# A change to a kernel

A Trainium2 kernel in raw Bass. Each change is traced through the code before it is run; then its result is given, and at the end why.

## The inputs

From the reference program:

~~~python
D_MODEL = 1024
BATCH = 1
SEQ = 512
DEPTH = 2
N_MIXERS = 2
HEAD_DIM = 64
V_DIM = 2 * HEAD_DIM
N_HEADS = D_MODEL // V_DIM
QK_WIDTH = N_HEADS * 2 * HEAD_DIM
V_WIDTH = N_HEADS * V_DIM
ROT_DIM = HEAD_DIM // 4
ROPE_THETA = 500000.0
Q_BLOCK = 128
CONV_WIDTH = 3
CONV_DIM = D_MODEL
D_FF = 4 * D_MODEL
EPS = 1e-6
N_ATTN = (DEPTH + 1) // 2
N_CONV = DEPTH // 2
N_A_LAYERS = DEPTH // 2
N_B_LAYERS = DEPTH - N_A_LAYERS
DN_ALPHA = (2 * DEPTH) ** 0.25
DN_BETA = (8 * DEPTH) ** -0.25
SSD_EXPAND = 2
SSD_D_INNER = SSD_EXPAND * D_MODEL
SSD_HEAD_DIM = 64
SSD_N_HEADS = SSD_D_INNER // SSD_HEAD_DIM
SSD_N_GROUPS = 8
SSD_HEADS_PER_GROUP = SSD_N_HEADS // SSD_N_GROUPS
SSD_D_STATE = 128
SSD_CONV = 4
SSD_CHUNK = 128
SSD_GN = SSD_N_GROUPS * SSD_D_STATE
SSD_CONV_DIM = SSD_D_INNER + 2 * SSD_GN
SSD_IN_DIM = 2 * SSD_D_INNER + 2 * SSD_GN + SSD_N_HEADS
SSD_DT_MIN = 0.001
SSD_DT_MAX = 0.1
MLA_N_HEADS = D_MODEL // 128
MLA_Q_RANK = 384
MLA_KV_RANK = 256
MLA_NOPE = 128
def setup_inputs(seed=0):
    out = dict(first_inputs(seed))
    for name, value in second_inputs(seed + 1).items():
        if name != "x":
            out[name + "_2"] = value
    return out
def setup_inputs(seed=0):
    import zlib
    import numpy as np
    out = dict(_drawn_inputs(seed))
    spreads = {}
    factors = {'attn_lambda_q2': 8.0,
     'norm_mlp_post': 3.092,
     'ssd_conv_b_2': 8.0,
     'ssd_D_2': 8.0,
     'ssd_norm_g_2': 8.0,
     'kv_norm_g_2': 8.0,
     'kv_up_k_2': 3.083,
     'q_down_proj_2': 2.676,
     'q_norm_g_2': 8.0,
     'q_up_proj_2': 2.731,
     'ffn_conv_b_2': 6.678}
    for name, (base, spread) in spreads.items():
        noise = np.random.default_rng([zlib.crc32(name.encode()), seed]).standard_normal(out[name].shape)
        drawn = base * np.exp(spread * noise) if base else spread * noise
        out[name] = __import__('jax').numpy.asarray(drawn.astype(out[name].dtype))
    for name, factor in factors.items():
        out[name] = (out[name] * factor).astype(out[name].dtype)
    return out
~~~

## The kernel

This version passes the check below. Parts that the changes do not touch are left out, as marked.

~~~python
import math
from contextlib import ExitStack, contextmanager
import numpy as np
import concourse.bass as bass
from concourse import mybir
F32 = mybir.dt.float32
F32R = mybir.dt.float32r
I32 = mybir.dt.int32
ACT = mybir.ActivationFunctionType
ALU = mybir.AluOpType
AX_X = mybir.AxisListType.X
P = 128
T = 512
TB = T // P
D = 1024
DT_ = D // P
HEADS = 8
NEG = -float(2 ** 100)
SEED = 8
# ... lines 20 to 26 left out
EPS = 1e-6
# ... lines 28 to 37 left out
FFN_HALVES = (10, 12)
MLA_NOPE, MLA_ROPE = 128, 64
# ... lines 40 to 62 left out
    def __init__(self, name, iters, slabs, ring):
        self.name, self.iters, self.slabs, self.ring = name, iters, slabs, ring
        self.first = None
# ... lines 66 to 70 left out
class Slab:
    def __init__(self, slot, k, width, source, use, freed):
        self.slot, self.k, self.width, self.source, self.use, self.freed = slot, k, width, source, use, freed
def loop(eng, n, start=0):
    return range(start, n)
SECTIONS = ("attention", "mlp 0", "conv", "mlp 1", "ssd", "ffn 0", "mla", "ffn 1")
def program(nc, a, out, sections=SECTIONS):
    ctx = ExitStack()
    V, NV = vector_columns()
    C, NC = constant_columns()
    def sb(name, shape, dt=F32):
        return ctx.enter_context(nc.sbuf_tensor(name, shape, dt))
    xT = sb("xT", [P, DT_, T])
    acc = sb("acc", [P, DT_, T])
# ... lines 85 to 88 left out
    hh = sb("hh", [P, DT_, T], F32R)
    hl = sb("hl", [P, DT_, T], F32R)
    bh = sb("bh", [P, 16, T], F32R)
    bl = sb("bl", [P, 16, T], F32R)
    vec = sb("vec", [P, NV])
# ... lines 94 to 96 left out
    positions = sb("positions", [64, T], I32)
    tmp = sb("tmp", [P, 6, T])
    cb = sb("cb", [P, 3, T])
# ... lines 100 to 103 left out
    ps = ctx.enter_context(nc.psum_tensor("ps", [P, 8, T], F32))
    ident, ones = con[:, C["ident"]:C["ident"] + P], con[:, C["ones"]:C["ones"] + P]
# ... lines 106 to 108 left out
    stat4, rstd4, half4 = sm[:, 0:4], sm[:, 4:8], sm[:, 8:12]
# ... lines 110 to 113 left out
    gather, gather2 = cb[:, 2, :], cb[:, 1, :]
    r_two, r_four, r_sum = fac[:, 0:4], fac[:, 4:8], fac[:, 8:12]
    lam2 = sm[:, 61:63]
    half_mean, shift_left, shift_sq, shift_scaled = (ln[:, 4 * k:4 * k + 4] for k in range(4))
    def new(name):
        return ctx.enter_context(nc.semaphore(name))
    class s:
# ... lines 121 to 125 left out
        sq_sum = new("sq_sum")
# ... lines 127 to 133 left out
        cross_stat = new("cross_stat")
        cross_var = new("cross_var")
        cross_rstd = new("cross_rstd")
        cross_bc = new("cross_bc")
        acc_sq = new("acc_sq")
        half_sum = new("half_sum")
# ... lines 140 to 146 stand in the diff
        var_done = new("var_done")
        rstd_done = new("rstd_done")
        diag_done = new("diag_done")
# ... lines 150 to 156 stand in the diff
        out_done = new("out_done")
        squared = new("squared")
# ... lines 159 to 167 left out
        conv_u = new("conv_u")
        conv_factor = new("conv_factor")
        b_scaled = new("b_scaled")
# ... lines 171 to 177 stand in the diff
        raw_done = new("raw_done")
        rot_done = new("rot_done")
        rope_done = new("rope_done")
        q_zero = new("q_zero")
        qk_hi = new("qk_hi")
        qk_lo = new("qk_lo")
        vt_done = new("vt_done")
        v_hi = new("v_hi")
        v_lo = new("v_lo")
# ... lines 187 to 271 left out
    def v(name, j=0):
        if isinstance(j, int):
            return vec[:, V[name] + j:V[name] + j + 1]
        return vec[:, bass.ds(j + V[name], 1)]
# ... lines 276 to 285 left out
    def stage(name, iters, slabs, ring=RING):
        stream.append(Stage(name, iters, slabs, ring))
        return stream[-1]
    def square_stage(name, w, m_tiles, per, kparts, col0=0, krow0=0):
        slabs = []
# ... lines 291 to 297 left out
    for section in sections:
# ... lines 299 to 308 left out
        elif section.startswith("mlp"):
            layer = int(section[-1])
# ... lines 311 to 314 left out
        elif section.startswith("ffn"):
            layer = int(section[-1])
# ... lines 317 to 351 left out
    slabs = []
    last_in, uses = [None] * RING, [0] * RING
    tables_read = None
    for st in stream:
        st.first = len(slabs)
        if st.name == "ssd out":
            tables_read = st.first
        for i in range(st.iters):
            for k, width, source in st.slabs:
                slot = min(range(st.ring), key=lambda x: -1 if last_in[x] is None else last_in[x])
                freed = last_in[slot]
                if slot == TABLES and tables_read is not None:
                    freed, tables_read = max(freed, tables_read), None
# ... lines 365 to 372 stand in the diff
                         slab.source).then_inc(s.landed[slab.slot], 16)
    class Split:
        def __init__(self):
            self.hi_next = self.lo_next = 0
        def hi(self, act, end):
            while self.hi_next < min(end, len(slabs)):
                slab = slabs[self.hi_next]
                act.wait_ge(s.landed[slab.slot], 16 * slab.use + 16)
                w = slice(0, slab.k * slab.width)
                act.activation(wh[:, slab.slot, w], stg[:, slab.slot, w], ACT.Copy).then_inc(s.hi_done, 1)
                self.hi_next += 1
        def lo(self, pool, end):
            while self.lo_next < min(end, len(slabs)):
                slab = slabs[self.lo_next]
                pool.wait_ge(s.hi_done, self.lo_next + 1)
                w = slice(0, slab.k * slab.width)
                pool.tensor_tensor(wl[:, slab.slot, w], stg[:, slab.slot, w], wh[:, slab.slot, w].bitcast(F32),
                                   ALU.subtract).then_inc(s.lo_done, 1)
                self.lo_next += 1
    split = Split()
# ... lines 393 to 400 left out
    def wait_product(eng, st, pos, i):
        eng.wait_ge(s.multiplied, st.at(pos, i) + 1)
# ... lines 403 to 406 left out
    def multiply(pe, st, pos, i, po, xh, xl, x0, col0=0, m=P, first=True, last=True, signal=True, ready=None):
        slab = slabs[st.at(pos, i)]
# ... lines 409 to 418 left out
    def multiply_together(pe, st, parts, i, h):
# ... lines 420 to 431 left out
    def tally(name, n):
        tallies[name] = tallies.get(name, 0) + n
        return tallies[name] - n
    class Dense:
        def __init__(self, st, xh, xl, parts, ready, kind, gather=None, from_parts=False, tail=0):
# ... lines 437 to 551 left out
            def low(n):
                lo_after(pool, self.st, (n % self.tiles + 1) * self.parts - 1, n // self.tiles)
# ... lines 554 to 602 left out
        def gpsimd(self, pool):
            if self.shift:
                return self.shifted_gpsimd(pool)
            lo_stage(pool, self.st)
# ... lines 607 to 620 left out
        def tensor(self, pe):
            for i in loop(pe, self.st.iters, int(self.norm)):
                for t in range(4):
                    pe.wait_ge(s.bank_free, 4 * i + (SEED + self.before + t - 3))
                    multiply(pe, self.st, t, i, ps[:, t, :], hh, hl, 0)
                    if self.norm and (i, t) == (3, 1):
                        self.h.stat(pe)
# ... lines 628 to 653 left out
        def gpsimd(self, pool):
            if self.norm:
                for j in range(DT_):
                    lo_after(pool, self.st, j % 4, 1 + j // 4)
                    self.h.add_up(pool, j)
            lo_stage(pool, self.st)
# ... lines 660 to 664 left out
    class Reduction:
# ... lines 666 to 668 left out
        def __init__(self, n, width, eps, bank, bank_in=7):
# ... lines 670 to 678 left out
        def square(self, act, j, src):
            act.wait_ge(s.stat_used, SEED + self.s0 + j - 1)
            act.activation(tmp[:, 4 + j % 2, :], src, ACT.Square).then_inc(s.stat_in, 1)
        def stat(self, pe, j):
            pe.wait_ge(s.stat_in, self.q0 + j + 1)
            src = tmp[:, 4 + j % 2, :]
            for b in range(TB):
                end = pe.matmul(ps[:, 7, b:b + 1], src[:, b * P:(b + 1) * P], ones[:, 0:1],
                                start=j == 0 and b == 0, stop=j == self.n - 1, skip_group_check=True)
            end.then_inc(s.stat_used, 1)
# ... lines 689 to 699 left out
        def tensor(self, pe):
            for j in range(self.n):
                self.stat(pe, j)
            self.spread(pe)
        def spread(self, pe):
            pe.wait_ge(s.diag_done, self.r + 1)
            pe.matmul(ps[:, self.bank, :], ones, diag[:], start=True, stop=True).then_inc(s.bc_done, 1)
# ... lines 707 to 717 left out
        def gpsimd(self, pool):
            pool.wait_ge(s.var_done, self.r + 1)
            pool.tensor_tensor(rstd4, stat4, half4, ALU.pow).then_inc(s.rstd_done, 1)
        def ready(self, eng):
            eng.wait_ge(s.bc_done, self.r + 1)
    class Deferred:
        def __init__(self, gain, layer):
            self.gain, self.layer = gain, layer
            self.h = tally("h", 2 * DT_)
            self.p0, self.a0 = tally("pre_sq", DT_), tally("pre_sum", DT_)
            self.s0 = tally("pre_stat", 1)
            self.f = tally("factor", 2)
        def square(self, act, j):
            if j > 1:
                act.wait_ge(s.pre_sum, self.a0 + j - 1)
            act.activation(tmp[:, 4 + j % 2, :], xT[:, j, :], ACT.Square).then_inc(s.pre_sq, 1)
        def add_up(self, pool, j):
            pool.wait_ge(s.pre_sq, self.p0 + j + 1)
            if j == 0:
                pool.tensor_copy(gather, tmp[:, 4, :]).then_inc(s.pre_sum, 1)
            else:
                pool.wait_ge(s.pre_sum, self.a0 + j)
                pool.tensor_tensor(gather, gather, tmp[:, 4 + j % 2, :], ALU.add).then_inc(s.pre_sum, 1)
        def stat(self, pe):
            pe.wait_ge(s.pre_sum, self.a0 + DT_)
            for b in range(TB):
                end = pe.matmul(ps[:, 7, b:b + 1], gather[:, b * P:(b + 1) * P], ones[:, 0:1],
                                start=b == 0, stop=True, skip_group_check=True)
            end.then_inc(s.pre_stat, 1)
        def vector(self, dve):
            dve.wait_ge(s.pre_stat, self.s0 + 1)
            dve.tensor_scalar(r_two, ps[:, 7, 0:4], 1.0 / D, EPS, ALU.mult, ALU.add).then_inc(s.factor_done, 1)
            dve.wait_ge(s.factor_done, self.f + 1)
            dve.scalar_tensor_tensor(r_four, r_two, EPS, r_two, ALU.mult, ALU.mult).then_inc(s.factor_done, 1)
        def wait_factor(self, eng):
            eng.wait_ge(s.factor_done, self.f + 2)
        def ready(self, pe, k):
            pe.wait_ge(s.h_lo, self.h + k + 1)
    class DeferredSpread:
        def __init__(self, gain, layer):
            self.gain, self.layer = gain, layer
            self.red = Reduction(2 * DT_, D, EPS, 7, bank_in=5)
            self.h = tally("h", 2 * DT_)
        def ready(self, pe, k):
            pe.wait_ge(s.h_lo, self.h + k + 1)
    class Plain:
        gain = None
        def __init__(self):
            self.h = tally("h", 2 * DT_)
# ... lines 767 to 801 stand in the diff
        STAT, SPREAD = (5, 9)
        def __init__(self, gain, layer, dense, then):
            self.gain, self.layer, self.dense, self.then = gain, layer, dense, then
# ... lines 805 to 815 left out
            self.m0, self.e0 = tally("tail_mm", d.tail), tally("tail_acc", n)
# ... lines 817 to 821 left out
        def tail_products(self, pe, half):
            d = self.dense
            st, cols = d.st, half_columns(half)
            for n in self.tail:
# ... lines 826 to 829 left out
                for q in range(d.parts):
                    pos = t * d.parts + q
                    slab = slabs[st.at(pos, i)]
# ... lines 833 to 850 left out
        def head_products(self, pe, half):
# ... lines 852 to 856 left out
            for j in range(DT_):
                pe.wait_ge(s.h_lo, self.then.h + half * DT_ + j + 1)
                for k, po in parts:
                    slab = slabs[k]
# ... lines 861 to 953 left out
        def low(self, eng, half, j):
            cols = half_columns(half)
            eng.wait_ge(s.h_hi, self.then.h + half * DT_ + j + 1)
            eng.tensor_tensor(hl[:, j, cols], self.source(j)[:, cols], hh[:, j, cols].bitcast(F32),
                              ALU.subtract).then_inc(s.h_lo, 1)
# ... lines 959 to 973 left out
        def done(self, eng, j, half=1):
# ... lines 975 to 977 left out
        def __init__(self, gain, layer, dense, then, factor=None):
            super().__init__(gain, layer, dense, then())
            self.factor = factor
            self.s1, self.v1, self.b1 = tally("cross_stat", 2), tally("cross_var", 2), tally("cross_bc", 2)
            self.n = tally("norm", 2 * DT_)
        def stat(self, pe, half):
            bank = self.bank[half, DT_ - 1]
            pe.wait_ge(s.sq_sum, self.a0 + self.number(half, DT_ - 1) + 1)
            for b in (2 * half, 2 * half + 1):
                end = pe.matmul(ps[:, bank, half * T // 2 + b:half * T // 2 + b + 1], gather[:, b * P:(b + 1) * P],
                                ones[:, 0:1], start=b == 2 * half, stop=True, skip_group_check=True)
            end.then_inc(s.cross_stat, 1)
        def spread(self, pe, half):
            bank = self.bank[half, DT_ - 1]
            pe.wait_ge(s.cross_rstd, self.r0 + half + 1)
            for b in (2 * half, 2 * half + 1):
                end = pe.transpose(ps[:, bank, b * P:(b + 1) * P], rstd4[:, b:b + 1].to_broadcast([P, P]), ident)
            end.then_inc(s.cross_bc, 1)
# ... lines 996 to 1030 left out
    class LayerCrossing(Crossing):
        squares = gather2
        def __init__(self, gain, bias, layer, dense, last=False):
            super().__init__(gain, layer, dense, None if last else Plain())
            self.bias = bias
            self.s1, self.v1, self.b1 = (dense.v0[x] + 1 for x in ("cross_stat", "cross_var", "cross_bc"))
            self.n, self.l0 = tally("norm", 4 * DT_), tally("ln_small", 6)
            self.f1 = dense.f0 + dense.full
            self.h = 0 if last else self.then.h
# ... lines 1040 to 1077 left out
        def low(self, eng, half, j):
            self.done(eng, j, half)
            super().low(eng, half, j)
# ... lines 1081 to 1095 left out
        def first(self, dve, half, j):
# ... lines 1097 to 1121 left out
    class DiffAttention:
        V_, K_, A_ = 8, 10, 11
# ... lines 1124 to 1126 left out
        def __init__(self, st, h):
            self.st, self.h = st, h
        def project(self, pe, h, c):
            multiply(pe, self.st, c, h, ps[:, 5 + c, :], hh, hl, 0)
# ... lines 1131 to 1148 left out
        def values(self, pe, h):
            pe.wait_ge(s.at_lo, 3 * h + 3)
            for b in range(TB):
                for kt in range(b + 1):
                    t, off = TRI[kt]
                    w = slice(off + (b - kt) * P, off + (b - kt + 1) * P)
                    k = slice(kt * P, (kt + 1) * P)
                    end = product(pe, ps[:, 4, b * P:(b + 1) * P], bh[:, self.A_ + t, w], bl[:, self.A_ + t, w],
                                  bh[:, self.V_, k], bl[:, self.V_, k], kt == 0, kt == b)
# ... lines 1158 to 1162 left out
        def turn_v(self, pe, h):
            pe.wait_ge(s.raw_done, 3 * h + 3)
            for b in range(TB):
# ... lines 1166 to 1192 stand in the diff
            body(0, False)
            for h in loop(pe, HEADS - 1, 1):
                body(h, True)
# ... lines 1196 to 1210 left out
        def raw(self, act, h, c):
            wait_product(act, self.st, c, h)
            act.activation(tmp[:, c, :], ps[:, 5 + c, :], ACT.Copy).then_inc(s.raw_done, 1)
            hi_after(act, self.st, c, h)
        def probs_hi(self, act, h):
            for b in range(3):
                act.wait_ge(s.at_done, 3 * h + b + 1)
                act.activation(bh[:, self.A_ + b, 0:TRI_W[b]], ps[:, b, 0:TRI_W[b]], ACT.Copy).then_inc(s.at_hi, 1)
        def out_squares(self, act, h):
            act.wait_ge(s.pv_done, h + 1)
            for b in range(TB):
                act.activation(tmp[:, 5, b * P:(b + 1) * P], ps[:, 4, b * P:(b + 1) * P], ACT.Square,
                               accum_out=oss[:, b:b + 1]).then_inc(s.o_sq, 1)
        def qk_hi(self, act, h):
            act.wait_ge(s.rope_done, 6 * h + 3)
            for c in range(2):
                rows = slice(64 * c, 64 * c + 64)
                act.activation(bh[rows, self.Q_[c], :], tmp[rows, 0, :], ACT.Copy).then_inc(s.qk_hi, 1)
            act.wait_ge(s.rope_done, 6 * h + 6)
# ... lines 1230 to 1236 stand in the diff
        def scalar(self, act):
            for c in range(3):
                self.raw(act, 0, c)
            self.qk_hi(act, 0)
            self.v_hi(act, 0)
            def body(h, before):
# ... lines 1243 to 1248 stand in the diff
                self.qk_hi(act, h + 1)
                self.raw(act, h + 1, 2)
                self.out_squares(act, h)
                self.v_hi(act, h + 1)
# ... lines 1253 to 1282 left out
        def probs_lo(self, dve, h):
            for b in range(3):
                dve.wait_ge(s.at_hi, 3 * h + b + 1)
                w = slice(0, TRI_W[b])
                dve.tensor_tensor(bl[:, self.A_ + b, w], ps[:, b, w], bh[:, self.A_ + b, w].bitcast(F32),
                                  ALU.subtract).then_inc(s.at_lo, 1)
        def out_norm(self, dve, h):
            dve.wait_ge(s.o_sq, 4 * h + 4)
            dve.tensor_scalar(ovar, oss, 1.0 / P, EPS, ALU.mult, ALU.add).then_inc(s.o_var, 1)
        def rope(self, dve, h, c):
            dve.wait_ge(s.rot_done, 2 * h + c + 1)
            dve.tensor_tensor(tmp[:, 3 + c, :], ps[:, 5 + c, :], self.sin, ALU.mult).then_inc(s.rope_done, 1)
            dve.tensor_tensor(tmp[:, c, :], tmp[:, c, :], self.cos, ALU.mult).then_inc(s.rope_done, 1)
            dve.wait_ge(s.rope_done, 6 * h + 3 * c + 2)
            dve.tensor_tensor(tmp[:, c, :], tmp[:, c, :], tmp[:, 3 + c, :], ALU.add).then_inc(s.rope_done, 1)
        def out_scaled(self, dve, h):
            dve.wait_ge(s.o_rstd, h + 1)
            dve.tensor_tensor(tmp[:, 5, :].rearrange("p (b e) -> p b e", b=TB),
                              ps[:, 4, :].rearrange("p (b e) -> p b e", b=TB),
                              orstd.rearrange("p (b a) -> p b a", a=1).to_broadcast([P, TB, P]),
                              ALU.mult).then_inc(s.o_norm, 1)
        def qk_lo(self, dve, h):
            for c in range(2):
                rows = slice(64 * c, 64 * c + 64)
                dve.wait_ge(s.qk_hi, 3 * h + c + 1)
                dve.tensor_tensor(bl[rows, self.Q_[c], :], tmp[rows, 0, :], bh[rows, self.Q_[c], :].bitcast(F32),
                                  ALU.subtract).then_inc(s.qk_lo, 1)
            dve.wait_ge(s.qk_hi, 3 * h + 3)
# ... lines 1311 to 1319 stand in the diff
                                     ALU.mult, ALU.subtract).then_inc(s.ot_lo, 1)
        def vector(self, dve):
            self.rope(dve, 0, 0)
            self.rope(dve, 0, 1)
            self.qk_lo(dve, 0)
            self.v_low(dve, 0)
            def body(h, before):
# ... lines 1327 to 1332 left out
                self.qk_lo(dve, h + 1)
# ... lines 1334 to 1341 left out
            self.probs_lo(dve, HEADS - 1)
            self.out_norm(dve, HEADS - 1)
# ... lines 1344 to 1349 stand in the diff
                    lo_after(pool, self.st, 2, h + 1)
                pool.wait_ge(s.o_var, h + 1)
                pool.tensor_tensor(orstd, ovar, half4, ALU.pow).then_inc(s.o_rstd, 1)
        def ready(self, pe, k):
            pe.wait_ge(s.ot_lo, SEED + k + 1)
    class ShortConv:
        r, r_squared = cb[:, 0, :], cb[:, 1, :]
        def __init__(self, st, h):
            self.st, self.h = st, h
            self.hid = hidden_before[0]
            hidden_before[0] += DT_
# ... lines 1361 to 1375 left out
        def scalar(self, act):
            for i in loop(act, 4):
                for u in range(2):
                    if i == 0 and u == 0:
                        self.h.red.ready(act)
                        act.activation(self.r, ps[:, 7, :], ACT.Copy).then_inc(s.conv_factor, 1)
                        act.activation(self.r_squared, ps[:, 7, :], ACT.Square).then_inc(s.conv_factor, 1)
                    act.wait_ge(s.conv_u, 2 * i + (SEED + u + 1))
                    act.activation(tmp[:, 3 * u + 2, :], tmp[:, 3 * u + 1, :], ACT.Copy,
                                   scale=v("conv_w", 16 + 2 * i + u)).then_inc(s.conv_scaled, 1)
# ... lines 1386 to 1415 left out
        def gpsimd(self, pool):
            self.h.red.gpsimd(pool)
            lo_stage(pool, self.st)
    class GatedUp:
        def __init__(self, st, layer, tile0, h):
            self.fresh = tile0 == 0
            self.st, self.w0, self.b0, self.h = st, layer * 3 * 2 * FFN_T + tile0, layer * 2 * FFN_T + tile0, h
            self.before = tally("ffn_bank", 4 * st.iters)
            self.n = tally("ffn_tiles", 2 * st.iters)
            self.hid = hidden_before[0]
            hidden_before[0] += 2 * st.iters
# ... lines 1427 to 1432 left out
        def tensor(self, pe):
            for i in loop(pe, self.st.iters, int(self.fresh)):
                for t in range(4):
                    pe.wait_ge(s.conv_read, 4 * i + (SEED + self.before + t - 3))
                    multiply(pe, self.st, t, i, ps[:, t, :], hh, hl, 0)
        def scalar(self, act):
            for i in loop(act, self.st.iters):
                for u in range(2):
                    act.wait_ge(s.hid_lo, 2 * i + (self.hid + u - 1))
                    for n in range(2):
                        wait_product(act, self.st, 2 * u + n, i)
                        act.activation(tmp[:, 3 * u + n, :], ps[:, 2 * u + n, :], ACT.Identity,
                                       bias=v("ffn_b", 2 * i + (self.b0 + n * FFN_T + u)),
                                       scale=self.taps(n, 2, i, u)).then_inc(s.ffn_scaled, 1)
# ... lines 1447 to 1470 left out
        def gpsimd(self, pool):
            lo_stage(pool, self.st)
    class Latents:
# ... lines 1474 to 1476 left out
        def __init__(self, st, h):
            self.st, self.h = st, h
            self.kv = Reduction(2, KV_RANK, EPS, 6)
            self.q = Reduction(3, Q_RANK, EPS, 6)
# ... lines 1481 to 1490 left out
        def scalar(self, act):
# ... lines 1492 to 1499 left out
            for j in range(3):
                act.wait_ge(s.kvq_copied, 4 + j)
                self.q.square(act, j, acc[:, 3 + j, :])
            wait_product(act, self.st, 5, 0)
            for n, (t, put) in enumerate(zip(self.TILES, self.PUT)):
                act.wait_ge(s.kvq_norm, n + 1)
                act.activation(hh[:, put, :], acc[:, t, :], ACT.Copy).then_inc(s.kvq_hi, 1)
            act.activation(hh[64:P, 5, :], acc[64:P, 3, :], ACT.Copy, scale=0.0).then_inc(s.kr_zero, 1)
            act.activation(hl[64:P, 5, :], acc[64:P, 3, :], ACT.Copy, scale=0.0).then_inc(s.kr_zero, 1)
            act.wait_ge(s.kr_done, 3)
            act.activation(hh[0:64, 5, :], acc[0:64, 2, :], ACT.Copy).then_inc(s.kvq_hi, 1)
            hi_after(act, self.st, 5, 0)
        def vector(self, dve):
            n = [0]
            def link(instruction):
                n[0] += 1
# ... lines 1516 to 1521 stand in the diff
                r = tmp[0:64, 2 + fn, :]
                link(dve.tensor_scalar(k, ang, 1.0 / (2 * math.pi), 0.25 * fn, ALU.mult, ALU.add))
                link(dve.tensor_scalar(k, k, ROUND, ROUND, ALU.add, ALU.subtract))
# ... lines 1525 to 1549 left out
            for n, (t, put) in enumerate(zip(self.TILES, self.PUT)):
                dve.wait_ge(s.kvq_hi, n + 1)
                dve.tensor_tensor(hl[:, put, :], acc[:, t, :], hh[:, put, :].bitcast(F32),
                                  ALU.subtract).then_inc(s.kvq_lo, 1)
# ... lines 1554 to 1556 left out
        def gpsimd(self, pool):
            split.lo(pool, self.st.end)
            self.kv.gpsimd(pool)
            self.q.gpsimd(pool)
            lo_stage(pool, self.st)
    class LatentAttention:
        QN, QR, KN, V_, A_ = 8, 9, 10, 11, 12
# ... lines 1564 to 1566 left out
        scale = (MLA_NOPE + MLA_ROPE) ** -0.5
        def __init__(self, st):
            self.st = st
# ... lines 1570 to 1572 left out
        def project_kv(self, pe, h):
            multiply(pe, self.st, 1, h, ps[:, 6, :], hh, hl, 0)
            slab = slabs[self.st.at(2, h)]
# ... lines 1576 to 1701 left out
        def low(self, dve, h, n, t, src, rows=P):
            dve.wait_ge(s.m_hi, 3 * h + n + 1)
            dve.tensor_tensor(bl[0:rows, t, :], src, bh[0:rows, t, :].bitcast(F32), ALU.subtract).then_inc(s.m_lo, 1)
# ... lines 1705 to 1746 left out
        def gpsimd(self, pool):
            lo_stage(pool, self.st)
        def ready(self, pe, k):
            pe.wait_ge(s.m_out_lo, SEED + k + 1)
# ... lines 1751 to 1755 left out
        def __init__(self, st, ssd):
            self.st, self.ssd = st, ssd
        def tensor(self, pe):
            pass
# ... lines 1760 to 1771 left out
        def scalar(self, act):
            hi_after(act, self.st, 0, 0)
            act.activation(exp_a, v("A_log")[0:SSD_H], ACT.Exp).then_inc(s.dt_exp, 1)
            act.wait_ge(s.dt_done, 2)
            act.activation(acc[0:SSD_H, 1, :], acc[0:SSD_H, 1, :], ACT.Exp, scale=-1.0).then_inc(s.dt_exp, 1)
# ... lines 1777 to 1815 left out
        def gpsimd(self, pool):
            lo_stage(pool, self.st)
    class Ssd:
# ... lines 1819 to 1824 left out
        def __init__(self, st, half, steps, before):
            self.before = before
            self.st, self.g0, self.i0, self.steps = st, GROUPS // 2 * half, half, steps
        def project(self, pe, i, pos):
            j = i + self.g0
            if pos in (1, 2):
                pe.wait_ge(s.z_silu, 2 * j + (SEED + pos - 2))
            else:
                pe.wait_ge(s.sc_conv, 4 * j + (SEED + max(0, pos - 2)))
            multiply(pe, self.st, pos, i - self.i0, ps[:, pos % 3, :], hh, hl, 0)
# ... lines 1835 to 2161 left out
        def gpsimd(self, pool):
            if self.i0 == 0:
                lo_after(pool, self.st, 5, 0)
            for i in range(4):
# ... lines 2166 to 2169 left out
                pool.tensor_tensor(orstd, ovar, half4, ALU.pow).then_inc(s.y_rstd, 1)
                if ahead:
                    lo_after(pool, self.st, 5, i + 1 - self.i0)
# ... lines 2173 to 2198 stand in the diff
                dve.wait_ge(s.lam_sum, 2 * n + 1)
                dve.reduce_sum(lam2[:, n:n + 1], tmp[:, 2 * n, 0:64], axis=AX_X).then_inc(s.lam_sum, 1)
            dve.tensor_scalar(vec[:, V["ssd_w"]:V["ssd_b"] + 32], vec[:, V["ssd_w"]:V["ssd_b"] + 32], 0.5, None,
                              ALU.mult).then_inc(s.lam_done, 1)
            dve.tensor_scalar(subg, v("subln"), 1.0 - LAMBDA_INIT, None, ALU.mult).then_inc(s.lam_done, 1)
            dve.wait_ge(s.lam_exp, 1)
# ... lines 2205 to 2229 stand in the diff
        def sync(self, sp):
            for half in range(2):
                cols = half_columns(half)
                for j in range(DT_):
# ... lines 2234 to 2244 stand in the diff
        def next_input(following=following):
            if following.startswith("mlp"):
                return Deferred("mlp_pre", int(following[-1]))
            if following == "conv":
# ... lines 2249 to 2255 stand in the diff
            x, h = crossing.done, crossing.then
        elif section == "conv":
            hid = hidden_before[0]
            crossing.next = add(ShortConv(st_conv, h))
            d = add(Dense(st_cout, bh, bl, 1, hidden_ready(hid), "copy", "squares", tail=2))
            crossing = add(SquareCrossing("mix_post", 1, d, next_input))
            x, h = crossing.done, crossing.then
        elif section.startswith("mlp"):
            layer = int(section[-1])
            norm = h
            for half in range(2):
                up, down = st_mlp[layer, half]
                hid = hidden_before[0]
                first = add(Up(up, h, norm=half == 0))
# ... lines 2270 to 2275 left out
        elif section.startswith("ffn"):
            layer = int(section[-1])
            for half in range(2):
                up, down = st_ffn[layer, half]
                hid = hidden_before[0]
                first = add(GatedUp(up, layer, half * FFN_HALVES[0], h))
# ... lines 2282 to 2287 left out
        elif section == "mla":
            crossing.next = add(Latents(st_lat, h))
            lat = add(LatentAttention(st_mla))
            d = add(Dense(st_mo, bh, bl, 1, lat.ready, "residual", "sums", tail=2))
            h = crossing = add(LayerCrossing("ln_mix_g", "ln_mix_b", 1, d))
            x = h.done
        elif section == "ssd":
            sizes = add(StepSizes(st_dt, st_ssd[0][0]))
            crossing.next = sizes
            for half in range(2):
                ssd = add(Ssd(st_ssd[half][0], half, sizes, d))
                kind = ("residual", None, True) if half == 0 else ("add", "sums", False, 2)
                d = add(Dense(st_ssd[half][1], bh, bl, 1, ssd.ready, *kind))
            h = crossing = add(LayerCrossing("ln_mix_g", "ln_mix_b", 0, d))
            x = h.done
    steps.append(Finish(x))
    with nc.Block() as block:
# ... lines 2305 to 2311 stand in the diff
            for sem in (s.sq_sum, s.bank_free, s.conv_read, s.acc_done, s.stat_used, s.squared, s.ot_lo, s.m_out_lo, s.sc_conv, s.z_silu, s.w_lo, s.decay_done,
                        s.y_copied, s.y_lo, s.y_stat, s.c_copied, s.conv_u, s.gated):
                pool.sem_inc(sem, SEED)
            for step in steps[:-1]:
                step.gpsimd(pool)
        @block.scalar
        def _(act):
            for step in steps[:-1]:
                step.scalar(act)
        @block.vector
        def _(dve):
            for step in steps[:-1]:
# ... lines 2324 to 2416 left out
~~~

## The check

Each version is built for the chip and then run in the instruction-level simulator with its race detector on. The run must end, and the outputs must be finite and agree with the reference within bounds. A version can fail by a data race, a semaphore race, a deadlock, NaN or inf, wrong values, a read of memory that it has not written, or a refusal by the build. The simulator fills memory that was never written with NaN and refuses most reads of bytes that still belong to an earlier tile.

## Change 1, to the kernel above

~~~diff
--- before.py
+++ after.py
@@ -140,7 +140,8 @@
         factor_done = new("factor_done")
         bank_free = new("bank_free")
         const_in = new("const_in")
-        x_in = new("x_in")
+        x_in = [new(f"x_in{k}") for k in range(2)]
+        vec_in = new("vec_in")
         const_r = new("const_r")
         stat_in = new("stat_in")
         stat_used = new("stat_used")
@@ -150,7 +151,6 @@
         bc_done = new("bc_done")
         normed = new("normed")
         x_new = new("x_new")
-        h_new = new("h_new")
         h_hi = new("h_hi")
         h_lo = new("h_lo")
         acc_done = new("acc_done")
@@ -171,7 +171,6 @@
         conv_scaled = new("conv_scaled")
         conv_tap = new("conv_tap")
         gated = new("gated")
-        lam_in = new("lam_in")
         lam_sum = new("lam_sum")
         lam_exp = new("lam_exp")
         lam_done = new("lam_done")
@@ -365,8 +364,8 @@
                 slabs.append(Slab(slot, k, width, source(i), uses[slot], freed))
                 last_in[slot] = len(slabs) - 1
                 uses[slot] += 1
-    def load_slabs(sp):
-        for slab in slabs:
+    def load_slabs(sp, first, end):
+        for slab in slabs[first:end]:
             if slab.freed is not None:
                 sp.wait_ge(s.multiplied, slab.freed + 1)
             sp.dma_start(stg[:, slab.slot, 0:slab.k * slab.width].rearrange("p (k c) -> p k c", k=slab.k),
@@ -767,35 +766,62 @@
         def ready(self, pe, k):
             pe.wait_ge(s.h_lo, self.h + k + 1)
     class PreNorm:
-        def __init__(self, gain, layer, waits):
-            self.gain, self.layer, self.waits = gain, layer, waits
-            self.red = Reduction(DT_, D, EPS, 4)
-            self.h, self.new = tally("h", DT_), tally("h_new", DT_)
+        BANK = 4
+        def __init__(self, gain, layer):
+            self.gain, self.layer = gain, layer
+            self.h = tally("h", DT_)
+            self.g0, self.sq0 = tally("sq_sum", DT_ + 1), tally("acc_sq", DT_)
+            self.v0 = {x: tally(x, 1) for x in ("cross_stat", "cross_var", "cross_rstd", "cross_bc")}
+        def g(self, j):
+            return v(self.gain, self.layer * DT_ + j)
         def scalar(self, act):
+            split.hi(act, 1)
+            act.wait_ge(s.vec_in, 16)
             for j in range(DT_):
-                self.waits(act, j)
-                self.red.square(act, j, xT[:, j, :])
+                x_loaded(act, j)
+                act.activation(hh[:, j, :], xT[:, j, :], ACT.Copy, scale=self.g(j)).then_inc(s.h_hi, 1)
+                if j % 4 == 3:
+                    split.hi(act, 2 + j // 4)
             for j in range(DT_):
-                act.wait_ge(s.h_new, self.new + j + 1)
-                act.activation(hh[:, j, :], acc[:, j, :], ACT.Copy).then_inc(s.h_hi, 1)
+                act.wait_ge(s.sq_sum, SEED + self.g0 + j)
+                act.activation(tmp[:, 4 + j % 2, :], xT[:, j, :], ACT.Square).then_inc(s.acc_sq, 1)
+        def vector(self, dve):
+            dve.memset(gather, EPS * D / P).then_inc(s.sq_sum, 1)
+            dve.wait_ge(s.vec_in, 16)
+            for j in range(DT_):
+                dve.wait_ge(s.h_hi, self.h + j + 1)
+                dve.scalar_tensor_tensor(hl[:, j, :], xT[:, j, :], self.g(j), hh[:, j, :].bitcast(F32), ALU.mult,
+                                         ALU.subtract).then_inc(s.h_lo, 1)
+            for j in range(DT_):
+                dve.wait_ge(s.acc_sq, self.sq0 + j + 1)
+                dve.wait_ge(s.sq_sum, SEED + self.g0 + j + 1)
+                dve.tensor_tensor(gather, gather, tmp[:, 4 + j % 2, :], ALU.add).then_inc(s.sq_sum, 1)
+        def stat(self, pe):
+            pe.wait_ge(s.const_r, 2)
+            pe.wait_ge(s.sq_sum, SEED + self.g0 + DT_ + 1)
+            for b in range(TB):
+                end = pe.matmul(ps[:, self.BANK, b:b + 1], gather[:, b * P:(b + 1) * P], ones[:, 0:1], start=b == 0,
+                                stop=True, skip_group_check=True)
+            end.then_inc(s.cross_stat, 1)
+        def variance(self, dve):
+            dve.wait_ge(s.cross_stat, self.v0["cross_stat"] + 1)
+            dve.tensor_scalar(stat4, ps[:, self.BANK, 0:4], 1.0 / D, None, ALU.mult).then_inc(s.cross_var, 1)
+        def spread(self, pe):
+            pe.wait_ge(s.cross_rstd, self.v0["cross_rstd"] + 1)
+            for b in range(TB):
+                end = pe.transpose(ps[:, self.BANK, b * P:(b + 1) * P], rstd4[:, b:b + 1].to_broadcast([P, P]), ident)
+            end.then_inc(s.cross_bc, 1)
+        def tables(self, dve):
+            dve.wait_ge(s.cross_bc, self.v0["cross_bc"] + 1)
+            for t in range(2):
+                dve.tensor_tensor(cb[:, t, :], cb[:, t, :], ps[:, self.BANK, :], ALU.mult).then_inc(s.lam_done, 1)
+            dve.wait_ge(s.lam_done, 5)
         def tensor(self, pe):
-            self.red.tensor(pe)
-        def vector(self, dve):
-            self.red.vector(dve)
-            self.red.ready(dve)
-            def low(j):
-                dve.wait_ge(s.h_hi, self.h + j + 1)
-                dve.tensor_tensor(hl[:, j, :], acc[:, j, :], hh[:, j, :].bitcast(F32),
-                                  ALU.subtract).then_inc(s.h_lo, 1)
-            for j in range(DT_):
-                self.waits(dve, j)
-                dve.scalar_tensor_tensor(acc[:, j, :], xT[:, j, :], v(self.gain, self.layer * DT_ + j),
-                                         ps[:, 4, :], ALU.mult, ALU.mult).then_inc(s.h_new, 1)
-                if j > 0:
-                    low(j - 1)
-            low(DT_ - 1)
+            pass
         def gpsimd(self, pool):
-            self.red.gpsimd(pool)
+            split.lo(pool, 3)
+            pool.wait_ge(s.cross_var, self.v0["cross_var"] + 1)
+            pool.tensor_tensor(rstd4, stat4, half4, ALU.pow).then_inc(s.cross_rstd, 1)
         def ready(self, pe, k):
             pe.wait_ge(s.h_lo, self.h + k + 1)
     class Crossing:
@@ -1166,27 +1192,35 @@
                 end = pe.transpose(ps[:, 7, b * P:(b + 1) * P], tmp[:, 2, b * P:(b + 1) * P], ident)
             end.then_inc(s.vt_done, 1)
         def out_transposed(self, pe, h, v_head):
-            pe.wait_ge(s.v_lo, v_head + 1)
+            pe.wait_ge(s.v_lo, TB * v_head + TB)
             pe.wait_ge(s.o_norm, h + 1)
             for b in range(TB):
                 end = pe.transpose(ps[:, 7, b * P:(b + 1) * P], tmp[:, 5, b * P:(b + 1) * P], ident)
             end.then_inc(s.ot_done, 1)
         def tensor(self, pe):
-            multiply_together(pe, self.st, [(c, ps[:, 5 + c, :]) for c in range(3)], 0, self.h)
+            for c in range(3):
+                multiply(pe, self.st, c, 0, ps[:, 5 + c, :], hh, hl, 0,
+                         ready=(lambda j: self.h.ready(pe, j), None,
+                                lambda j: self.h.stat(pe) if j == 5 else None)[c])
             self.turn(pe, 0)
             self.turn_v(pe, 0)
+            self.h.spread(pe)
+            for c in range(2):
+                pe.wait_ge(s.rope_done, 3 * c + 1)
+                self.project(pe, 1, c)
+            pe.wait_ge(s.lam_done, 3)
             def body(h, before):
                 self.scores(pe, h)
                 if before:
                     self.out_transposed(pe, h - 1, h)
-                self.project(pe, h + 1, 0)
-                self.project(pe, h + 1, 1)
+                    self.project(pe, h + 1, 0)
+                    self.project(pe, h + 1, 1)
                 self.probs_turned(pe, h)
                 self.turn(pe, h + 1)
                 if before:
                     pe.wait_ge(s.ot_lo, h + SEED)
                 else:
-                    pe.wait_ge(s.v_lo, 1)
+                    pe.wait_ge(s.v_lo, TB)
                 self.project(pe, h + 1, 2)
                 self.values(pe, h)
                 self.turn_v(pe, h + 1)
@@ -1230,7 +1264,10 @@
             act.activation(bh[:, self.K_, :], tmp[:, 1, :], ACT.Copy).then_inc(s.qk_hi, 1)
         def v_hi(self, act, h):
             act.wait_ge(s.vt_done, h + 1)
-            act.activation(bh[:, self.V_, :], ps[:, 7, :], ACT.Copy).then_inc(s.v_hi, 1)
+            act.wait_ge(s.cross_rstd, 1)
+            for b in range(TB):
+                k = slice(b * P, (b + 1) * P)
+                act.activation(bh[:, self.V_, k], ps[:, 7, k], ACT.Copy, scale=rstd4[:, b:b + 1]).then_inc(s.v_hi, 1)
         def out_hi(self, act, h):
             act.wait_ge(s.ot_done, h + 1)
             act.activation(tile(bh, h), ps[:, 7, :], ACT.Copy, scale=subg).then_inc(s.ot_hi, 1)
@@ -1243,6 +1280,8 @@
                 self.exps(act, h)
                 if before:
                     self.out_hi(act, h - 1)
+                else:
+                    act.wait_ge(s.qk_lo, 3)
                 self.raw(act, h + 1, 0)
                 self.raw(act, h + 1, 1)
                 self.probs_hi(act, h)
@@ -1311,9 +1350,11 @@
             dve.tensor_tensor(bl[:, self.K_, :], tmp[:, 1, :], bh[:, self.K_, :].bitcast(F32),
                               ALU.subtract).then_inc(s.qk_lo, 1)
         def v_low(self, dve, h):
-            dve.wait_ge(s.v_hi, h + 1)
-            dve.tensor_tensor(bl[:, self.V_, :], ps[:, 7, :], bh[:, self.V_, :].bitcast(F32),
-                              ALU.subtract).then_inc(s.v_lo, 1)
+            for b in range(TB):
+                k = slice(b * P, (b + 1) * P)
+                dve.wait_ge(s.v_hi, TB * h + b + 1)
+                dve.scalar_tensor_tensor(bl[:, self.V_, k], ps[:, 7, k], rstd4[:, b:b + 1],
+                                         bh[:, self.V_, k].bitcast(F32), ALU.mult, ALU.subtract).then_inc(s.v_lo, 1)
         def out_lo(self, dve, h):
             dve.wait_ge(s.ot_hi, h + 1)
             dve.scalar_tensor_tensor(tile(bl, h), ps[:, 7, :], subg, tile(bh, h).bitcast(F32),
@@ -1344,6 +1385,8 @@
             self.out_scaled(dve, HEADS - 1)
             self.out_lo(dve, HEADS - 1)
         def gpsimd(self, pool):
+            split.lo(pool, 5)
+            pool.wait_ge(s.qk_lo, 3)
             lo_after(pool, self.st, 2, 0)
             for h in loop(pool, HEADS):
                 if h < HEADS - 1:
@@ -1516,6 +1559,7 @@
                 instruction.then_inc(s.ang_done, 1)
                 dve.wait_ge(s.ang_done, n[0])
             ang, k = tmp[0:64, 0, :], tmp[0:64, 1, :]
+            dve.wait_ge(s.const_in, 10 * 16)
             link(dve.tensor_copy(ang, positions[:]))
             link(dve.tensor_scalar(ang, ang, v("inv_freq")[0:64], None, ALU.mult))
             for fn in range(2):
@@ -2173,26 +2217,39 @@
         def ready(self, pe, k):
             pe.wait_ge(s.y_lo, SEED + 2 * self.g0 + k + 1)
     class Start:
+        def __init__(self, norm):
+            self.norm = norm
         def sync(self, sp):
-            for j in range(0, DT_, 4):
-                sp.dma_start(xT[:, j:j + 4, :], a["xT"][j * P:(j + 4) * P, :].rearrange("(k p) t -> p k t", p=P))\
-                    .then_inc(s.x_in, 16)
+            def x_pair(k):
+                sp.dma_start(xT[:, 2 * k:2 * k + 2, :],
+                             a["xT"][2 * k * P:(2 * k + 2) * P, :].rearrange("(k p) t -> p k t", p=P))\
+                    .then_inc(s.x_in[k // 2], 16)
+            load_slabs(sp, 0, 1)
+            sp.dma_start(vec[:], a["vecs"]).then_inc(s.vec_in, 16)
+            x_pair(0)
+            x_pair(1)
+            load_slabs(sp, 1, 2)
+            x_pair(2)
+            x_pair(3)
+            load_slabs(sp, 2, 3)
             sp.dma_start(con[:], a["consts"][:, 0:C["mask"]]).then_inc(s.const_in, 16)
-            sp.dma_start(vec[:], a["vecs"]).then_inc(s.const_in, 16)
             sp.dma_start(acc[:, 0:2, :].rearrange("p a t -> p (a t)")[:, 0:P + HPG * P],
                          a["consts"][:, C["mask"]:C["cos"]]).then_inc(s.const_in, 16)
             sp.dma_start(cb[:, 0:2, :].rearrange("p a t -> p (a t)"),
                          a["consts"][:, C["cos"]:C["cos"] + 2 * T]).then_inc(s.const_in, 16)
             sp.dma_start(gmask[:], a["consts"][:, C["gmask"]:C["gmask"] + GROUPS]).then_inc(s.const_in, 16)
-            sp.dma_start(positions[:], a["positions_2"].to_broadcast([64, T])).then_inc(s.const_in, 16)
             for n, x in enumerate(("attn_lambda_q1", "attn_lambda_k1", "attn_lambda_q2", "attn_lambda_k2")):
                 sp.dma_start(tmp[:, n, 0:64], a[x].to_broadcast([P, 64])).then_inc(s.const_in, 16)
+            load_slabs(sp, 3, 5)
+            sp.dma_start(positions[:], a["positions_2"].to_broadcast([64, T])).then_inc(s.const_in, 16)
         def vector(self, dve):
-            dve.memset(half4, -0.5).then_inc(s.lam_in, 1)
-            dve.wait_ge(s.const_in, 10 * 16)
+            dve.memset(half4, -0.5)
+            self.norm.vector(dve)
+            dve.wait_ge(s.const_in, 9 * 16)
             dve.tensor_copy(ident_r, ident).then_inc(s.const_r, 1)
             dve.tensor_copy(cr[:, P:], acc[:, 0:2, :].rearrange("p a t -> p (a t)")[:, 0:P + HPG * P])\
                 .then_inc(s.const_r, 1)
+            self.norm.variance(dve)
             for n in range(2):
                 dve.tensor_tensor(tmp[:, 2 * n, 0:64], tmp[:, 2 * n, 0:64], tmp[:, 2 * n + 1, 0:64],
                                   ALU.mult).then_inc(s.lam_sum, 1)
@@ -2205,25 +2262,25 @@
             dve.scalar_tensor_tensor(lam, lam2[:, 1:2], -LAMBDA_INIT, lam2[:, 0:1],
                                      ALU.add, ALU.subtract).then_inc(s.lam_done, 1)
             dve.wait_ge(s.lam_done, 3)
+            self.norm.tables(dve)
         def scalar(self, act):
-            act.wait_ge(s.lam_sum, 4)
-            act.activation(lam2, lam2, ACT.Exp).then_inc(s.lam_exp, 1)
-            act.wait_ge(s.x_in, 32)
+            self.norm.scalar(act)
             for c in range(2):
                 other = slice(64 - 64 * c, 128 - 64 * c)
                 act.activation(bh[other, DiffAttention.Q_[c], :], xT[other, 0, :], ACT.Copy,
                                scale=0.0).then_inc(s.q_zero, 1)
                 act.activation(bl[other, DiffAttention.Q_[c], :], xT[other, 0, :], ACT.Copy,
                                scale=0.0).then_inc(s.q_zero, 1)
+            act.wait_ge(s.lam_sum, 4)
+            act.activation(lam2, lam2, ACT.Exp).then_inc(s.lam_exp, 1)
             split.hi(act, lead(stream[0]))
         def tensor(self, pe):
-            pe.wait_ge(s.const_r, 2)
-            pe.wait_ge(s.lam_done, 3)
+            pass
         def gpsimd(self, pool):
-            pool.wait_ge(s.lam_in, 1)
+            self.norm.gpsimd(pool)
             split.lo(pool, lead(stream[0]))
     def x_loaded(eng, j):
-        eng.wait_ge(s.x_in, 32)
+        eng.wait_ge(s.x_in[j // 4], 32)
     class Finish:
         def __init__(self, waits):
             self.waits = waits
@@ -2234,11 +2291,11 @@
                     self.waits(sp, j, half)
                     sp.dma_start(out[j * P:(j + 1) * P, cols], xT[:, j, cols]).then_inc(s.out_done, 16)
             sp.wait_ge(s.out_done, 16 * 2 * DT_)
-    steps = [Start()]
+    steps = []
     def add(step):
         steps.append(step)
         return step
-    x, h, d = x_loaded, None, None
+    x, h, d = None, None, None
     for n, section in enumerate(sections):
         last = n == len(sections) - 1
         following = "" if last else sections[n + 1]
@@ -2249,7 +2306,8 @@
                 return DeferredSpread("mix_pre", 1)
             return Plain() if following == "ssd" else None
         if section == "attention":
-            h = add(PreNorm("mix_pre", 0, x))
+            h = PreNorm("mix_pre", 0)
+            add(Start(h))
             att = add(DiffAttention(st_att, h))
             d = add(Dense(st_o, bh, bl, 1, att.ready, "copy", "squares", tail=2))
             crossing = add(SquareCrossing("mix_post", 0, d, next_input))
@@ -2305,7 +2363,7 @@
         @block.sync
         def _(sp):
             steps[0].sync(sp)
-            load_slabs(sp)
+            load_slabs(sp, 5, len(slabs))
             steps[-1].sync(sp)
         @block.gpsimd
         def _(pool):
~~~

### Trace

1. The hunks in order.
 - Semaphores: `x_in` becomes a list of two, `vec_in` is new, `h_new` and `lam_in` go.
 - `load_slabs` takes a range.
 - `PreNorm` is rewritten: `hh`/`hl` hold the split of gain times x without the rstd; squares are summed in `gather` (`cb[:, 2]`); statistic and spread use PSUM bank 4; rstd goes into `rstd4` and into `cb[:, 0:2]`.
 - `DiffAttention`: V is scaled per 128-column block by `rstd4`, `v_hi`/`v_lo` count TB per head, and projections for head 1 move earlier.
 - `Latents.vector`: a new wait on `const_in` for `10 * 16`.
 - `Start`: DMA order changes, `vec` moves to `vec_in`, `positions` goes last, the wait becomes `9 * 16`, and the norm is called from here.
 - `x_loaded`, `steps` and the block's `load_slabs` call follow.

2. x and vec loading. `x_pair(k)` increments `x_in[k // 2]` by 16, so pairs 0 and 1 bring `x_in[0]` to 32 and pairs 2 and 3 bring `x_in[1]` to 32. `x_loaded` waits `x_in[j // 4] >= 32`: j=0..3 needs both of the first pairs, j=4..7 both of the last. The Trainium skill warns that two DMAs in flight on one semaphore make an intermediate value meaningless; 32 is the full total of each, so the wait is sound. `vec_in` has one DMA and both Scalar and Vector wait 16 before reading the gain. Closed.

3. The sum of squares. `sq_sum` is seeded with 8 by gpsimd, and `g0 = 0` for the first caller. Vector's memset adds 1. Scalar's j=0 waits 8, which the memset alone cannot reach; j=1 waits 9, so seed and memset both; j=2 waits 10, meaning add 0 has released `tmp[:, 4]`. Vector's add j waits `acc_sq >= j+1` and `sq_sum >= 9+j`; after j=7 the count is 17. `stat` waits 8+0+8+1 = 17. Can two different sets of increments meet one wait? Each threshold needs the seed plus the exact earlier chain, so no.

4. The value of the mean. The memset puts `EPS * D / P` on 128 partitions; the ones product sums it to `EPS * D`, and `1.0 / D` yields EPS. Q and K get rstd through the cos and sin tables, V through `rstd4`. The arithmetic agrees with the normalisation.

5. `half4` loses its `lam_in` increment. Does Pool's `ALU.pow` read it unordered? Pool waits `cross_var >= 1`, raised by Vector's `variance`, issued after the memset and after several Vector self-waits whose instructions follow that memset. The Trainium skill gives VectorE as a strict FIFO, with a next operation held until the pipe empties in the usual case. A small doubt only.

6. Start-up cycle. PE products c=0,1,2 need `h_lo` and low slabs 0..2; Pool makes those by `split.lo(pool, 3)` before it waits for `cross_var`. `stat` is called inside product c=2 at j=5 and needs `const_r >= 2` and `sq_sum >= 17`. Vector raises `const_r` after `norm.vector` and after `const_in >= 144`; neither needs product c=2. `cross_stat`, `cross_var`, `cross_rstd` then go PE, Vector, Pool, PE (`spread` after the turns). The turns need Scalar's `raw`, which follows `lam_sum >= 4`; Vector reaches that after `variance`. `tables` waits `cross_bc`, after which rope 0 runs. No cycle in the printed lines, provided the DMAs that make up 144 arrive.

7. Bank and buffer reuse. `tmp[:, 0:4]` holds the lambda vectors until `lam_sum` 4, which Scalar passes before `raw` overwrites them. Bank 4 is read by `tables`; PE overwrites it, in `scores(0)` and then in `values(0)`, only after `qk_lo >= 3`, which Vector raises after `tables`. The early `project(pe, 1, c)` waits `rope_done >= 3c+1`: 1 for c=0, 4 for c=1, each being the sin product that reads bank 5+c. Scalar's early `raw(1, 0)` now waits `qk_lo >= 3`, so `tmp[:, 0]` and `tmp[:, 1]` are no longer being read. These close.

8. Counts for V. `v_hi` raises 4 per head; `v_low` waits `TB*h + b + 1`, so head 0 is 1..4 and head 7 is 29..32. `out_transposed` waits `TB*v_head + TB`, which is 8 for v_head 1. Consistent.

9. `const_in`. Which DMAs still raise it? Before the change: con, vec, mask into `acc`, cos/sin into `cb`, gmask, positions, four lambdas: 1+1+1+1+1+1+4 = 10, matching `10 * 16`. After the change: con 1, mask 2, cos/sin 3, gmask 4, four lambdas 8, positions 9. `vec` now ends in `.then_inc(s.vec_in, 16)`. The total is 9 × 16 = 144.

10. Waits on that count. Start's `dve.wait_ge(s.const_in, 9 * 16)` needs all nine, positions included. Positions comes after `load_slabs(sp, 3, 5)`; any slot wait there would be on an already early product, such as slab 0, which does not need Vector's constants. So 144 arrives.
 `Latents.vector` then has `dve.wait_ge(s.const_in, 10 * 16)`, that is 160. Is there a tenth increment? `Start.sync` is printed whole, and the block's sync program is that call, then `load_slabs` (raising `s.landed`), then the final stores (raising `out_done`). No printed line adds another 16. The old count of exactly 10 also matched the old full wait.

11. Consequence. Vector stops at `Latents.vector` before its first `link`. No angle, no rope table, no `kvq` low parts are produced. PE, Scalar and Pool in the mla section depend on Vector, and sync waits for `multiplied` or for the final `x` before storing. The wait is met on no schedule.

12. Weighing. The possible doubt over `half4` ordering is weak, and the start-up chain, PSUM reuse and V counts close. The certain fault is the threshold 160 against a total of 144, caused by `vec` leaving `const_in`. The forecast is a hang in the mla section with Vector waiting on `const_in`. The left-out lines could overturn this only by holding a tenth increment.

Verdict before the run: it deadlocks (chance of passing: 4 in 100).

### Result

The version failed with a data race.

~~~text
PsumBankConflict: PSUM bank conflict (core 0): DVE READ(ps) and the earlier Activation READ(ps) both use PSUM bank 7, partitions 0-31, and nothing orders them: the earlier instruction is Activation instruction #38 and engine DVE is only synchronized with Activation instructions through #35.
Prior Instruction I-2428 : ACT Activation out=[dt.float32r@bh_set+4480:[[8192, 128], [1, 128]]] in=[dt.float32@ps_set+3968:[[4096, 128], [1, 128]], 0, dt.float32@sm_set+7:[[64, 128], [1, 1]], 0] func=ActivationFunctionType.Copy  update:S[v_hi]++1
Current Instruction I-6290 : DVE TensorScalarPtr wait:S[v_hi]>=1 out=[dt.float32r@bl_set+4096:[[8192, 128], [1, 128]]] in=[dt.float32@ps_set+3584:[[4096, 128], [1, 128]], dt.float32@sm_set+4:[[64, 128], [1, 1]], dt.float32@bh_set+4096:[[8192, 128], [1, 128]]] op0=AluOpType.mult reverse0=False op1=AluOpType.subtract reverse1=False apply_transpose=False is_tensor_scalar_addr=False is_scalar_tensor_tensor=True is_tensor_tensor_scan=False negate_second_output=False  update:S[v_lo]++1
~~~

## Trying a fix

The message pairs Vector's first `v_low` read of `ps` bank 7, columns 0 to 127, waiting `v_hi>=1`, with Activation instruction #38, which reads the same bank from column 384: block 3 of `v_hi`. Vector is synchronized only through #35, block 0. The change split one activation into four, and `TB * h + b + 1` releases block b while Scalar still reads later blocks. Disjoint columns do not help; the Trainium skill's PSUM page counts read against read by bank and quadrant. Vector must wait for all four, `TB * h + TB`, before its loop. That keeps the per-block scaling and needs no other bank. Separately, `Latents.vector` waits for 160, but `vec` moved to `vec_in` and the nine printed `const_in` DMAs give 144, so that threshold needs mending too.

~~~diff
--- before.py
+++ after.py
@@ -1351,7 +1351,7 @@
                               ALU.subtract).then_inc(s.qk_lo, 1)
         def v_low(self, dve, h):
+            dve.wait_ge(s.v_hi, TB * h + TB)
             for b in range(TB):
                 k = slice(b * P, (b + 1) * P)
-                dve.wait_ge(s.v_hi, TB * h + b + 1)
                 dve.scalar_tensor_tensor(bl[:, self.V_, k], ps[:, 7, k], rstd4[:, b:b + 1],
                                          bh[:, self.V_, k].bitcast(F32), ALU.mult, ALU.subtract).then_inc(s.v_lo, 1)
@@ -1560,5 +1560,5 @@
                 dve.wait_ge(s.ang_done, n[0])
             ang, k = tmp[0:64, 0, :], tmp[0:64, 1, :]
-            dve.wait_ge(s.const_in, 10 * 16)
+            dve.wait_ge(s.const_in, 9 * 16)
             link(dve.tensor_copy(ang, positions[:]))
             link(dve.tensor_scalar(ang, ang, v("inv_freq")[0:64], None, ALU.mult))
~~~

For head 0 the wait is 4 and for head 7 it is 32, exactly what Scalar raises, so all bank 7 reads of a head by Scalar precede Vector's. Scalar needs no `v_lo` within those four, so no cycle arises. The 144 in `Latents` is reachable and covers `positions`. Start's 144 stays, since 128 would race with the ninth DMA. The risk left is a later fault hidden by this one, perhaps around `half4` or the early projections. Chance of passing: 82 in 100.

The patched version passed the check.

The pass confirms that one wait for all four `v_hi` counts orders the bank 7 reads; the patched version was not run on a chip. This cures the race and gives up only the overlap of Vector's first blocks with Scalar's later ones. No run tested the `Latents` hunk alone, so the hang at 160 rests on the count of DMAs in the printed lines. Its new wait for 144 repeats the one Vector already made in `Start`.

## Why change 1 failed

The deciding rule is on the Trainium skill's page "PSUM — Partial Sum Buffer": two engines may not access one bank × quadrant at once, reads against reads included. The earlier kernel used one activation and `h + 1`, so its wait covered the whole bank read.

On a chip the overlap would do harm: the same page measured ScalarE-read with VectorE-read raising the error even at disjoint columns, with colliding reads mostly returning wrong data.

The trace in hindsight. Step 8 went wrong. It tallied "head 0 is 1..4 and head 7 is 29..32" and closed with "Consistent", checking only that the counts match, not what each count leaves running. Step 7, on bank reuse, visited banks 4 and 5+c and skipped bank 7.

Steps 9 and 10 count correctly. The hang they lead to is likely real but was never reached in a run: the race in attention's first head comes before the mla section, and the patched version lowers that threshold to the printed total. Step 12 therefore ranked a later fault as the first and called PSUM reuse closed.

To carry over. When a change splits one engine's PSUM access into pieces with a semaphore count each, check that every piece is ordered, before or after, against each access of another engine to that bank × quadrant, since even column-disjoint reads by two engines collide when they overlap in time.
